# A change to a kernel

A Trainium2 kernel in raw Bass. Each change is traced through the code before it is run; then its result is given, and at the end why.

## The inputs

From the reference program:

~~~python
D_MODEL = 1024
BATCH = 1
SEQ = 1024
DEPTH = 1
MIX_WIDTH = D_MODEL
HG_HEADS = 4
HG_DK = 128
HG_DV = 128
HG_KEY_WIDTH = HG_HEADS * HG_DK
HG_VAL_WIDTH = HG_HEADS * HG_DV
HG_CHUNK = 64
ATT_HEADS = 8
ATT_KV_HEADS = 2
ATT_GROUP = ATT_HEADS // ATT_KV_HEADS
ATT_HD = 64
ATT_Q_WIDTH = ATT_HEADS * ATT_HD
ATT_KV_WIDTH = ATT_KV_HEADS * ATT_HD
WINDOW = 128
ATT_BLOCK = 128
HG_COLS = 2 * HG_KEY_WIDTH + 2 * HG_VAL_WIDTH
ATT_COLS = ATT_Q_WIDTH + 2 * ATT_KV_WIDTH
IN_COLS = HG_COLS + ATT_COLS
D_FF = 2816
CONV_W = 3
EPS = 1e-6
POOL_WINDOWS = (2, 4, 8, 16)
N_POOL_GROUPS = len(POOL_WINDOWS)
POOL_GROUP_DIM = D_MODEL // 8
POOL_W = N_POOL_GROUPS * POOL_GROUP_DIM
FOX_HEADS = 8
FOX_HEAD_DIM = 64
FOX_W = FOX_HEADS * FOX_HEAD_DIM
Q_BLOCK = 128
OFF_POOL = 0
OFF_Q = OFF_POOL + POOL_W
OFF_K = OFF_Q + FOX_W
OFF_V = OFF_K + FOX_W
OFF_F = OFF_V + FOX_W
OFF_GP = OFF_F + FOX_HEADS
OFF_GF = OFF_GP + D_MODEL
IN_W = OFF_GF + D_MODEL
N_MEM = 256
X_HEADS = 4
def setup_inputs(seed=0):
    out = dict(first_inputs(seed))
    for name, value in second_inputs(seed + 1).items():
        if name != "x":
            out[name + "_2"] = value
    return out
def setup_inputs(seed=0):
    import zlib
    import numpy as np
    out = dict(_drawn_inputs(seed))
    spreads = {}
    factors = {'b_attn': 3.208,
     'hg_norm_w': 4.715,
     'sinks': 8.0,
     'norm_ffn_w': 3.562,
     'conv_b': 4.933,
     'conv_b_2': 8.0}
    for name, (base, spread) in spreads.items():
        noise = np.random.default_rng([zlib.crc32(name.encode()), seed]).standard_normal(out[name].shape)
        drawn = base * np.exp(spread * noise) if base else spread * noise
        out[name] = __import__('jax').numpy.asarray(drawn.astype(out[name].dtype))
    for name, factor in factors.items():
        out[name] = (out[name] * factor).astype(out[name].dtype)
    return out
~~~

## The kernel

This version passes the check below. Parts that the changes do not touch are left out, as marked.

~~~python
from contextlib import ExitStack
import concourse.bass as bass
from concourse import mybir
F32 = mybir.dt.float32
F32R = mybir.dt.float32r
BF16 = mybir.dt.bfloat16
I32 = mybir.dt.int32
U8 = mybir.dt.uint8
ALU = mybir.AluOpType
ACT = mybir.ActivationFunctionType
AX = mybir.AxisListType
P = 128
T = 1024
D = 1024
KT = D // P
HALF = 512
# ... lines 17 to 19 left out
NBLK = T // P
# ... lines 21 to 23 left out
HG = 4
LEVELS = 7
# ... lines 26 to 34 left out
PCOL = {}
for _t, _rows in enumerate(PARAM_ROWS):
    _at = 0
    for _name, _n in _rows:
# ... lines 39 to 44 stand in the diff
        return w.rearrange("o (k p) n -> p (o k) n", p=P)
    w_in, w_out, w_gate, w_up = (tiles(a[n]) for n in ("w_in", "w_out", "w_gate", "w_up"))
    w_in2, w_up2 = (tiles(a[n]) for n in ("w_in_2", "w_up_2"))
    w_pool, w_fox, w_mix = (tiles(a[n]) for n in ("w_pool_br_2", "w_fox_br_2", "w_mix_out_2"))
    w_xq, w_xkv, w_xo = (tiles(a[n]) for n in ("w_xq_2", "w_xkv_2", "w_xo_2"))
    def cols(w, base, step, n=CH):
        return lambda i: w[:, :, bass.ds(i * step + base, n)]
# ... lines 52 to 83 left out
        for slot, _ in chunks:
            used[slot] += iters
    return out
def program(nc, a, out):
# ... lines 88 to 101 left out
    with ExitStack() as ctx:
        def sb(name, shape, dt=F32):
            return ctx.enter_context(nc.sbuf_tensor(name, shape, dt))
        def sem(name):
            return ctx.enter_context(nc.semaphore(name))
        def dram(name, shape):
            return nc.dram_tensor(name, shape, F32, kind="Internal").ap()
        def two_names(name, shape):
            at = (nc.sbuf_base + 31) // 32 * 32
            t = sb(name, shape, F32R)
# ... lines 112 to 115 left out
        raw = [sb(f"raw{s}", [P, 2048]) for s in range(2)]
# ... lines 117 to 119 left out
        wl = tuple(WL[:, s * 2048:(s + 1) * 2048] for s in range(3))
        wh2f, wl2f = WHf[:, 2 * 2048:3 * 2048], WLf[:, 2 * 2048:3 * 2048]
        SC = sb("SC", [P, 6144])
# ... lines 123 to 129 stand in the diff
        lvl = sb("lvl", [P, LEVELS, P], U8)
        small = sb("small", [P, 104])
        natural = sb("natural", [P, 32])
# ... lines 133 to 141 left out
        PS = ctx.enter_context(nc.psum_tensor("PS", [P, 8, HALF], F32))
        def pair(n):
            return PS[:, 2 * n:2 * n + 2, :].rearrange("p b n -> p (b n)")
        def sc(at, n):
            return SC[:, at:at + n]
        def half(h):
            return slice(h * HALF, (h + 1) * HALF)
        def pc(name, j=0):
            t, at, _ = PCOL[name]
# ... lines 151 to 157 left out
        v1 = dram("v1", (T, 512))
# ... lines 159 to 165 left out
        mv = dram("mv", (MEM, 512))
        act_rows = dram("act_rows", (DFF, T))
        raw_loaded = [sem(f"raw_loaded{s}") for s in range(3)]
# ... lines 169 to 175 stand in the diff
        passed = {e.engine: sem(f"passed_{n}") for n, e in (("act", nc.scalar), ("dve", nc.vector), ("pool", nc.gpsimd), ("sp", nc.sync))}
        shared = {}
        class Count:
            def __init__(self, semaphore, base):
                self.sem, self.base = semaphore, base
            def __call__(self, value):
                return self.sem, self.base + value
        def counter(name, total):
            if name not in shared:
                shared[name] = [sem(name), 0]
            semaphore, base = shared[name]
            shared[name][1] += total
            return Count(semaphore, base)
# ... lines 189 to 226 left out
        class Enter(Stage):
# ... lines 228 to 238 left out
            def load(self, sp, q):
                sp.dma_start(XN[:, 2 * q:2 * q + 2, :], a["x"].rearrange("o (b p) n -> p (o b) n", p=P)[:, 2 * q:2 * q + 2, :])\
                  .then_inc(self.x_loaded[q].sem, 16)
            def load_memory(self, sp):
                sp.dma_start(MN, a["mem_2"].rearrange("o (b p) n -> p (o b) n", p=P)).then_inc(mem_loaded.sem, 16)
            def turned(self, h, k):
# ... lines 245 to 259 left out
            def scalar(self, act):
                prow = PR.rearrange("p (t n) -> p t n", t=4)
                act.wait_ge(consts_ready, 1)
                for t, names in enumerate(PARAM_ROWS):
                    for name, n in names:
                        _, at, _ = PCOL[name]
# ... lines 266 to 289 left out
                act.wait_ge(consts_ready, N_CONSTS)
                for h in range(2):
# ... lines 292 to 297 left out
                    for b in (4 * h + 2, 4 * h + 3):
                        act.activation(XN[:, b, :], XN[:, b, :], ACT.Copy, scale=natural[:, 20 + b:21 + b]).then_inc(self.by_act.sem, 1)
# ... lines 300 to 333 left out
            def tensor(self, pe):
                pe.wait_ge(consts_ready, N_CONSTS)
                self.raw_tiles(pe, 0, range(KT))
                pe.wait_ge(*self.prm_loaded(16 * (N_PARAM_DMAS + 2)))
                for t in range(4):
                    pe.transpose(PS[:, 6, t * P:(t + 1) * P], PR[:, t * P:(t + 1) * P], ident[:])
# ... lines 340 to 351 left out
            def vector(self, dve):
                n = [0]
                def done(ins):
                    n[0] += 1
# ... lines 356 to 375 stand in the diff
                    dve.wait_ge(*self.rs(h + 1))
                    for b in (4 * h, 4 * h + 1):
                        dve.tensor_scalar(XN[:, b, :], XN[:, b, :], natural[:, 20 + b:21 + b], None, ALU.mult).then_inc(self.by_dve.sem, 1)
                def low(h):
                    for k in range(KT):
                        dve.wait_ge(*self.hi[h](k + 1))
                        dve.scalar_tensor_tensor(out=UL[:, k, half(h)], in0=PS[:, self.bank(h, k), :], scalar=pc("norm_mix_w", k),
                                                 in1=UH[:, k, half(h)].bitcast(F32), op0=ALU.mult, op1=ALU.subtract).then_inc(self.lo[h].sem, 1)
                raw(0, range(KT))
                dve.wait_ge(*self.p_full(1))
                done(dve.tensor_copy(prm[:].rearrange("p t n -> p (t n)"), PS[:, 6, :]))
# ... lines 387 to 390 left out
                low(0)
# ... lines 392 to 395 left out
                _, at, _ = PCOL["lb_logits"]
# ... lines 397 to 411 left out
        class HalfNorm:
# ... lines 413 to 418 left out
                def s(what, total):
                    return [counter(f"half_{what}{h}", total) for h in range(2)]
# ... lines 421 to 529 left out
            def add(self, dve, h, k):
# ... lines 531 to 572 left out
            def low(self, dve, h, k):
# ... lines 574 to 652 left out
        class FFN(Stage):
            GROUPS = FG - 1
# ... lines 655 to 712 left out
            def halves(self, g):
                return (0, 1) if g < 2 else (1, 0)
# ... lines 715 to 770 left out
            def taps(self, g, f, col0):
                def col(name, base):
                    t, at, _ = PCOL[name]
# ... lines 774 to 888 left out
            def scalar(self, act):
# ... lines 890 to 908 left out
                def gate_tap(g, f):
                    _, _, w2, b = self.taps(g, f, 0)
# ... lines 911 to 917 left out
                def up_taps(g):
                    if not self.second:
                        return
                    for f in self.halves(g):
                        _, _, w2, b = self.taps(g, f, 22)
# ... lines 923 to 1007 left out
            def vector(self, dve):
# ... lines 1009 to 1050 left out
                def gate(g, f):
                    w0, w1, _, _ = self.taps(g, f, 0)
                    older(self.g[f], self.tokens_of(0, f), w0, w1, self.tap, self.at(g, f), self.c1, self.c2)
                def up_conv(g, f):
                    w0, w1, _, _ = self.taps(g, f, 22)
# ... lines 1056 to 1188 left out
            def sync(self, sp):
# ... lines 1190 to 1212 left out
                def load_acts(n):
                    last = 2 * self.GROUPS - 1
# ... lines 1215 to 1267 left out
            def gpsimd(self, pool):
                def units(c):
# ... lines 1270 to 1277 left out
                    def low(j):
# ... lines 1279 to 1292 left out
                def rows(n):
# ... lines 1294 to 1301 left out
                    for j in range(5):
# ... lines 1303 to 1305 left out
                        if j:
                            cols = slice((j - 1) * HALF, j * HALF)
                            pool.wait_ge(*self.rows_hi(4 * n + j))
                            ins = pool.tensor_tensor(wl[slot][:, cols], raw[n % 2][:, cols], wh[slot][:, cols].bitcast(F32), ALU.subtract)
# ... lines 1310 to 1316 left out
        class First(Stage):
# ... lines 1318 to 1333 left out
            def setup(self):
                c = counter
                n = sum(self.parts(what) for what, _, _, _ in self.CHUNKS)
# ... lines 1337 to 1341 left out
                release("in1_fq", 1, self.h_full, 4, 0)
                at = 0
                for what, _, seg, pos in self.CHUNKS:
                    at += self.parts(what)
                    release(seg, pos, self.q_full, at, 0)
                self.m_full, self.m_hi, self.m_lo = c("half_acc1", KT), c("half_hi0", KT), c("half_lo0", KT)
                per_head = {"f_loaded": 16, "q_loaded": 16, "v_loaded": 16, "g_loaded": 16, "fk": 2, "scan": 8, "dd": 14, "ex": 7, "mr": 7, "pl": 8, "pr": 8, "e0": 2}
                def s(what):
                    return c("hgrn_" + what, HG * per_head.get(what, 1))
                self.f_loaded, self.q_loaded, self.v_loaded, self.g_loaded = s("f_loaded"), s("q_loaded"), s("v_loaded"), s("g_loaded")
                self.fk, self.lnf, self.scan = s("fk"), s("lnf"), s("scan")
# ... lines 1353 to 1364 stand in the diff
                self.F = self.E[1]
                self.R = self.S
                self.ends = sm[:, 0:NBLK]
                self.g, self.f = aHf[:, 0, :], aHf[:, 1, :]
                self.level = [PS[:, 4, :], PS[:, 5, :]]
# ... lines 1370 to 1377 left out
                self.wK = [self.KE, self.KET]
                self.wV = self.E[0]
                self.vz = aLf[:, 1, :]
# ... lines 1381 to 1386 stand in the diff
                        if h == 0:
                            pe.wait_ge(w_ready[pos], use("in1_fq", pos, 0) + 2)
                        H, L = weights(pos, KT)
# ... lines 1390 to 1395 left out
            def products(self, pe):
                n = 0
                for what, _, seg, pos in self.CHUNKS:
# ... lines 1399 to 1444 left out
            def sums(self, pe, h):
                pe.wait_ge(*self.sq(h + 1))
                pe.wait_ge(*self.kc(h + 1))
                if h == HG - 1:
                    pe.wait_ge(*self.wV_ready(1))
                for x in range(2):
                    mm = pe.matmul(pair(1)[:, half(x)], ones[:], self.o[:, half(x)], start=True, stop=True)
                mm.then_inc(self.ss.sem, 1)
            def head_step(self, pe, h, p):
                def c(t, n):
                    return t[:, n * P:(n + 1) * P]
                if p == 0:
                    pe.wait_ge(*self.fk(h * 2 + 2))
                    pe.wait_ge(*self.q_loaded(h * 16 + 16))
                    if h:
                        pe.wait_ge(*self.kc(h))
                    else:
                        pe.wait_ge(*self.m_lo(KT))
                    for n in range(NBLK):
                        mm = pe.matmul(c(pair(1), n), c(self.k, n), c(self.q, n), start=True, stop=True)
# ... lines 1465 to 1477 stand in the diff
                    self.sums(pe, h - 1)
                if p == 3:
                    pe.wait_ge(*self.ke(h + 1))
                    pe.wait_ge(*(self.l2(h) if h else self.pr(1)))
                    for n in range(NBLK):
# ... lines 1483 to 1492 stand in the diff
                if p == 8:
                    pe.wait_ge(*self.pr(h * 8 + 8))
                    pe.wait_ge(*self.st(h * 7 + 7))
                    pe.wait_ge(*self.q0(h + 1))
                    for n in range(NBLK):
                        mm = pe.matmul(c(pair(3), n), c(self.v, n), c(self.ST, n), start=True, stop=n == 0)
                        if n:
                            mm = pe.matmul(c(pair(3), n), c(self.S, n), c(self.Q0, n), start=False, stop=True)
                    mm.then_inc(self.oo.sem, 1)
            SPREAD = 3
            def scores_at(self, u):
                return pair(2) if u <= self.SPREAD else pair(2 * (u % 2))
            def window_keys(self, b):
                return (0, 1) if b == 0 else (b - 1, 2)
            def turn_values(self, pe):
                pe.wait_ge(*self.vz_done)
                pe.wait_ge(*self.kc(HG))
                for n in range(NBLK):
                    mm = pe.transpose(pair(1)[:, n * P:(n + 1) * P], self.vz[:, n * P:(n + 1) * P], ident[:])
                mm.then_inc(self.wV_turned.sem, 1)
            def window(self, pe, products):
                def scores(u):
                    g, b = u // 8, u % 8
                    k0, nk = self.window_keys(b)
                    if b == 0:
                        pe.wait_ge(*self.w_loaded[g](64))
                    if u == 0:
                        pe.wait_ge(*self.pr(HG * 8))
# ... lines 1521 to 1526 left out
                    for i in range(4):
                        r, t = i // 2, i % 2
                        rows = slice(r * 64, (r + 1) * 64)
# ... lines 1530 to 1532 left out
                def turn(u):
                    k0, nk = self.window_keys(u % 8)
# ... lines 1535 to 1540 left out
                def values(u):
                    g, b = u // 8, u % 8
                    k0, nk = self.window_keys(b)
# ... lines 1544 to 1580 left out
            def scalar(self, act):
# ... lines 1582 to 1587 left out
                for j, (z, func, scale) in enumerate(((zf1, ACT.Sigmoid, 1.0), (zf1, ACT.Sigmoid, 1.0), (zq1, ACT.Copy, HG_SCALE), (zq1, ACT.Copy, HG_SCALE))):
# ... lines 1589 to 1591 left out
                    act.activation(sc(j * T, T), pair(j), func, scale=scale).then_inc(self.h_done.sem, 1)
                    act.wait_ge(*self.h_done(j + 1))
                    store(j, z[(j % 2) * P:(j % 2 + 1) * P, :], sc(j * T, T), "ffqq"[j] + str(j % 2))
                def evacuations():
                    n, tile = 0, 0
                    for what, i, seg, pos in self.CHUNKS:
                        for part in range(self.parts(what)):
# ... lines 1599 to 1625 left out
                            if what in ("mk", "mv") or not first:
                                act.wait_ge(*self.q_done(n))
                                rows = slice(f * P, (f + 1) * P)
                                vt = v1.rearrange("(t p) n -> p t n", p=P)
                                if what in ("f", "g", "q", "a"):
                                    store(j, {"f": zf1, "g": zg1, "q": zq1, "a": aq1}[what][rows, :], z, what + str(f))
                                elif what == "v":
                                    store(j, vt[:, 2 * part - 2:2 * part + 2, i * CH:(i + 1) * CH], z.rearrange("p (t n) -> p t n", t=4), f"v{i}{part // 2}")
# ... lines 1634 to 1641 left out
                def load(dst, src, loaded, *names):
                    for name in names:
                        act.wait_ge(*stored[name])
                    act.dma_start(dst, src).then_inc(loaded.sem, 16)
                def load_rows(dst, src, h, loaded, what):
                    load(dst, src[h * P:(h + 1) * P, :], loaded, what + str(h))
                def load_values(h):
                    load(self.v.rearrange("p (c n) -> p c n", c=NBLK), v1.rearrange("(c p) n -> p c n", p=P)[:, :, h * P:(h + 1) * P],
                         self.v_loaded, f"v{h // 2}0", f"v{h // 2}1")
                def logarithm(h):
                    act.wait_ge(*self.fk(h * 2 + 1))
                    act.wait_ge(*(self.mr(h * LEVELS) if h else self.fk(2)))
                    act.activation(self.E[0], self.F if h else self.E[0], ACT.Ln).then_inc(self.lnf.sem, 1)
                evacuated = evacuations()
                for n in range(self.AHEAD):
                    if n == 1:
                        for k in range(KT):
# ... lines 1659 to 1661 left out
                            act.activation(UM[0][:, k, :], self.memory_tile(k), ACT.Copy, scale=pc("mem_g_2", k)).then_inc(self.m_hi.sem, 1)
                    if n == 2:
                        load(self.KE, zf1[0:P, :], self.f_loaded, "f0")
                        load_rows(self.q, zq1, 0, self.q_loaded, "q")
# ... lines 1666 to 1674 left out
                def squares(h):
# ... lines 1676 to 1678 left out
                    act.activation(self.o, pair(3), ACT.Square).then_inc(self.sq.sem, 1)
                def log_of_sums(h):
                    act.wait_ge(*self.ss(h + 1))
                    act.activation(self.R, pair(1), ACT.Ln, bias=eps, scale=1.0 / P).then_inc(self.l2.sem, 1)
# ... lines 1683 to 1685 left out
                def head_step(h, p):
                    def decay(l):
                        act.wait_ge(*self.dd(h * 14 + 2 * (l + 1)))
                        act.activation(self.E[l % 2], self.E[l % 2], ACT.Exp).then_inc(self.ex.sem, 1)
                    if p == 0:
# ... lines 1691 to 1694 left out
                        act.wait_ge(*self.scan(h * 8 + 8))
                        act.activation(self.ends.rearrange("p (n t) -> p n t", t=1),
                                       self.b.rearrange("p (n t) -> p n t", n=NBLK)[:, :, P - 1:P], ACT.Exp).then_inc(self.e0.sem, 1)
                        act.activation(self.Q0, self.b, ACT.Exp).then_inc(self.e0.sem, 1)
                        act.wait_ge(*self.de(h + 1))
                        act.activation(self.KE, self.KE, ACT.Exp).then_inc(self.ee.sem, 1)
                    if p == 1:
                        decay(1)
                        if h + 1 < HG:
                            act.wait_ge(*self.fk(h * 2 + 2))
                            load_rows(self.f, zf1, h + 1, self.f_loaded, "f")
# ... lines 1706 to 1709 left out
                        decay(2)
                    if p == 3:
                        decay(3)
# ... lines 1713 to 1718 stand in the diff
                            act.wait_ge(*self.n2(h))
                            act.dma_start(o1[(h - 1) * P:h * P, :], self.o).then_inc(self.o_stored.sem, 16)
                        load_rows(self.g, zg1, h, self.g_loaded, "g")
# ... lines 1722 to 1724 left out
                    if p == 7 and h + 1 < HG:
                        act.wait_ge(*self.mr(h * LEVELS + LEVELS))
                        act.wait_ge(*self.q0(h + 1))
                        load_rows(self.q, zq1, h + 1, self.q_loaded, "q")
                    if h == HG - 1:
# ... lines 1730 to 1735 left out
                        if p == 8:
                            act.wait_ge(*self.mr(HG * LEVELS))
# ... lines 1738 to 1740 left out
                            act.activation(self.wV, pair(1), ACT.Copy).then_inc(self.wV_ready.sem, 1)
# ... lines 1742 to 1753 left out
                last = HG - 1
# ... lines 1755 to 1764 left out
                def turned(u):
# ... lines 1766 to 1771 left out
                    act.activation(sc((3 + u % 2) * T, n), pair(1)[:, 0:n], ACT.Copy).then_inc(self.pt_done.sem, 1)
                def high(u):
                    g, b = u // 8, u % 8
                    act.wait_ge(*self.wo_full(u + 1))
                    act.activation(UH[:, 4 + 2 * g:6 + 2 * g, b * P:(b + 1) * P], PS[:, 6 + u % 2, 0:CH].rearrange("p (t n) -> p t n", t=2),
                                   ACT.Copy).then_inc(self.wo_hi.sem, 1)
                for t in range(16 + 4):
# ... lines 1779 to 1784 left out
                    if t in self.HEADS_AT:
                        h = self.HEADS_AT.index(t)
                        act.wait_ge(*self.o_loaded(16))
                        act.activation(UH[:, h, :], ULf[:, h, :], ACT.Copy).then_inc(self.o_hi.sem, 1)
                    if t == 1:
                        root(last)
                    if t == 4:
                        act.wait_ge(*self.n2(HG))
                        act.activation(UH[:, last, :], self.o, ACT.Copy).then_inc(self.hi.sem, 1)
                    if t == 0:
                        log_of_sums(last)
                    if t < self.SPREAD:
                        next(evacuated)
                    if t == self.SPREAD:
                        load_queries(2)
                        load_queries(3)
                        act.wait_ge(*self.o_stored(16 * last))
                        act.dma_start(ULf[:, 0:last, :], o1.rearrange("(k p) t -> p k t", p=P)).then_inc(self.o_loaded.sem, 16)
            def columns(self, what, u):
                return sm[:, what * 8 + (u % 2) * 4:what * 8 + (u % 2) * 4 + 4]
            def vector(self, dve):
                for k in range(KT):
                    dve.wait_ge(*self.m_hi(k + 1))
                    dve.scalar_tensor_tensor(out=UM[1][:, k, :], in0=self.memory_tile(k), scalar=pc("mem_g_2", k), in1=UM[0][:, k, :].bitcast(F32),
                                             op0=ALU.mult, op1=ALU.subtract).then_inc(self.m_lo.sem, 1)
# ... lines 1810 to 1815 stand in the diff
                                             op0=ALU.mult, op1=ALU.mult).then_inc(self.n1.sem, 1)
                def gated(h):
                    dve.wait_ge(*self.n1(h + 1))
                    dve.wait_ge(*self.g_loaded(h * 16 + 16))
                    dve.tensor_tensor(self.o, self.o, self.g, ALU.mult).then_inc(self.n2.sem, 1)
                def head_step(h, p):
                    def exponents(l):
                        m = 64 >> l
                        b0, b1 = halves(self.b, m)
                        e0, e1 = halves(self.E[l % 2], m)
                        ref = b0[:, :, m - 1:m].to_broadcast([P, T // (2 * m), m])
                        if l >= 2:
                            dve.wait_ge(*self.mr(h * LEVELS + (l - 1)))
                        dve.tensor_tensor(e0, ref, b0, ALU.subtract).then_inc(self.dd.sem, 1)
# ... lines 1830 to 1853 stand in the diff
                            dve.wait_ge(*self.mr(h * LEVELS))
# ... lines 1855 to 1861 stand in the diff
                            s = slice(n * P, (n + 1) * P)
                            dve.tensor_tensor_scan(self.b[:, s], ones[:], self.E[0][:, s], 0.0, ALU.mult, ALU.add).then_inc(self.scan.sem, 1)
# ... lines 1864 to 1871 stand in the diff
                    if p == 1:
# ... lines 1873 to 1881 stand in the diff
                        decayed(p - 1)
                    if 2 <= p:
                        placed(p - 2)
                    if p == 2:
                        dve.wait_ge(*self.ee(h + 1))
                        dve.tensor_tensor(self.KE, self.k, self.KE, ALU.mult).then_inc(self.ke.sem, 1)
                        dve.wait_ge(*self.e0(h * 2 + 2))
# ... lines 1889 to 1895 left out
                    if p == 7:
                        dve.wait_ge(*self.kv(h + 1))
                        for n in range(NBLK - 1):
                            s0, s1 = slice(n * P, (n + 1) * P), slice((n + 1) * P, (n + 2) * P)
                            if n == 0:
                                dve.tensor_copy(self.S[:, s1], pair(3)[:, s0]).then_inc(self.st.sem, 1)
                            else:
                                dve.wait_ge(*self.st(h * 7 + n))
                                dve.scalar_tensor_tensor(out=self.S[:, s1], in0=self.S[:, s0], scalar=self.ends[:, n:n + 1],
                                                         in1=pair(3)[:, s0], op0=ALU.mult, op1=ALU.add).then_inc(self.st.sem, 1)
# ... lines 1906 to 1909 left out
                def maximum(u):
# ... lines 1911 to 1929 left out
                    dve.tensor_tensor(pairs(es), pairs(nm), by_parity(psink), ALU.add).then_inc(self.m_ready.sem, 1)
                def divide(u):
# ... lines 1932 to 1934 left out
                    dve.tensor_tensor(den, den, es, ALU.add).then_inc(self.p_ready.sem, 1)
# ... lines 1936 to 1942 left out
                def low(u):
# ... lines 1944 to 1946 left out
                    dve.tensor_tensor(t, PS[:, 6 + u % 2, 0:CH].rearrange("p (t n) -> p t n", t=2),
                                      UH[:, 4 + 2 * g:6 + 2 * g, b * P:(b + 1) * P].bitcast(F32), ALU.subtract).then_inc(self.wo_lo.sem, 1)
                last = HG - 1
                for t in range(16 + 4):
# ... lines 1951 to 1958 left out
                    if t == 5:
                        dve.wait_ge(*self.hi(1))
                        dve.tensor_tensor(UL[:, last, :], self.o, UH[:, last, :].bitcast(F32), ALU.subtract).then_inc(self.lo.sem, 1)
# ... lines 1962 to 1967 left out
        class Second(Stage):
# ... lines 1969 to 2100 left out
            def scores(self, pe, u):
# ... lines 2102 to 2111 left out
                for c in range(0, n, HALF):
                    e = min(c + HALF, n)
                    for r in range(2):
                        rows = slice(r * 64, (r + 1) * 64)
# ... lines 2116 to 2171 left out
            def scalar(self, act):
# ... lines 2173 to 2228 left out
                def turned(u, i):
# ... lines 2230 to 2292 left out
            def load(self, act, j):
                s = j % 2
                act.dma_start(self.Q[s], zqk[j * P:(j + 1) * P, :]).then_inc(self.loaded[s].sem, 16)
                act.dma_start(self.K[s], zqk[(4 + j) * P:(5 + j) * P, :]).then_inc(self.loaded[s].sem, 16)
                for r in range(2):
                    act.dma_start(self.bias[s][r], fnc[2 * j + r, :].partition_broadcast(P)).then_inc(self.loaded[s].sem, 16)
            def vector(self, dve):
# ... lines 2300 to 2312 left out
                def done(ins):
                    n[0] += 1
                    ins.then_inc(self.pool_steps.sem, 1)
                    dve.wait_ge(*self.pool_steps(n[0]))
# ... lines 2317 to 2332 left out
                def turned(u, i):
# ... lines 2334 to 2372 left out
        class Branches(Stage):
# ... lines 2374 to 2378 left out
                def s(what, n):
                    return self.count(what, n)
# ... lines 2381 to 2410 left out
            def load(self, act, n):
                i, pos, f = n // 8, n // 4 % 2, n % 4
                if n >= 4:
                    act.wait_ge(*(self.free(n - 3) if (n - 4) // 4 % 2 == 0 else self.used((n - 4) // 8 * 4 + f + 1)))
                if n == 0:
                    act.wait_ge(*self.second.o_full(32))
                    for j in range(2):
                        act.wait_ge(*self.second.zst[j](16 * 18))
                act.dma_start(sc(f * T, T), zgate[i * HALF + pos * D + f * P:i * HALF + pos * D + (f + 1) * P, :]).then_inc(self.loaded[f].sem, 16)
# ... lines 2420 to 2441 left out
            def vector(self, dve):
                second = self.second
                def low(k):
# ... lines 2445 to 2462 left out
        class Chain(Stage):
# ... lines 2464 to 2648 left out
            def scalar(self, act):
# ... lines 2650 to 2685 left out
                def turned(g):
# ... lines 2687 to 2748 left out
            def vector(self, dve):
# ... lines 2750 to 2782 left out
                def turned(g):
# ... lines 2784 to 2787 left out
                def low(g):
# ... lines 2789 to 2854 left out
        class Closing:
# ... lines 2856 to 2904 left out
            def finish(self, dve, b):
                dve.wait_ge(*self.rstd_ready(b + 1))
                dve.wait_ge(*self.ffn.y_free(2 * b + 2))
                if b == 0:
                    dve.wait_ge(*self.turned_act(NBLK))
                    dve.wait_ge(*self.turned_dve(NBLK))
                r = (UHf, ULf)[b // 4][:, 2 * (b % 4):2 * (b % 4) + 2, half(0)]
                x = XT[:, b, :].rearrange("p (a n) -> p a n", a=2)
                for i in ((0, 1) if b == 7 else (slice(0, 2),)):
                    dve.scalar_tensor_tensor(out=x[:, i], in0=x[:, i], scalar=natural[:, 16 + b:17 + b], in1=r[:, i], op0=ALU.mult, op1=ALU.add)\
                       .then_inc(self.done.sem, 1)
            def store(self, sp):
                for b in range(NBLK):
                    for i, at in enumerate((half(0), half(1)) if b == 7 else (slice(0, T),)):
                        sp.wait_ge(*self.done(b + i + 1))
                        sp.dma_start(out[b * P:(b + 1) * P, at], XT[:, b, at]).then_inc(self.st[(b + i) % 4].sem, 16)
                for j in range(4):
                    sp.wait_ge(*self.st[j](48 if j == 0 else 32))
# ... lines 2923 to 2941 left out
        def _(sp):
# ... lines 2943 to 2970 left out
        def _(pool):
            n = 0
            def const(ins):
                ins.then_inc(consts_ready, 1)
            prow = ULf[:, 7, half(1)]
            const(pool.memset(prow, 0.0))
            for s in range(3):
                pool.sem_inc(w_ready[s], 1)
            const(pool.memset(ident[:], 0.0))
            const(pool.memset(ones[:], 1.0))
            const(pool.memset(bmask[:].rearrange("p a n -> p (a n)"), 0.0))
            const(pool.memset(eps, EPS))
# ... lines 2983 to 2991 stand in the diff
                                     pattern=[[1, P]], channel_multiplier=-1))
            const(pool.affine_select(out=bmask[:, 1, :], in_=bmask[:, 1, :], compare_op=ALU.is_ge, fill=NEG, base=0,
# ... lines 2994 to 2999 stand in the diff
                    for pos, (slot, src) in enumerate(chunks):
                        ap = src(i)
# ... lines 3002 to 3011 left out
                        for j in range(5):
# ... lines 3013 to 3015 left out
                            if j:
                                cols = slice((j - 1) * n, j * n)
                                pool.wait_ge(hi_done[slot], u * 4 + j)
                                low = pool.tensor_tensor(wl[slot][:, cols], raw[slot % 2][:, cols], wh[slot][:, cols].bitcast(F32), ALU.subtract)
                        low.then_inc(w_ready[slot], 1)
# ... lines 3021 to 3037 left out
        def _(pe):
            run(pe, "tensor", pe_stage)
        @block.scalar
        def _(act):
            run(act, "scalar", act_stage)
        @block.vector
        def _(dve):
# ... lines 3045 to 3059 left out
~~~

## The check

Each version is built for the chip and then run in the instruction-level simulator with its race detector on. The run must end, and the outputs must be finite and agree with the reference within bounds. A version can fail by a data race, a semaphore race, a deadlock, NaN or inf, wrong values, a read of memory that it has not written, or a refusal by the build. The simulator fills memory that was never written with NaN and refuses most reads of bytes that still belong to an earlier tile.

## Change 1, to the kernel above

~~~diff
--- before.py
+++ after.py
@@ -39,6 +39,7 @@
         PCOL[_name] = (_t, _at, _n)
         _at += _n
 N_CONSTS = 28
+N_MASK_STEPS = 3
 N_PARAM_DMAS = sum(len(r) for r in PARAM_ROWS)
 def weight_segments(a):
     def tiles(w):
@@ -123,7 +124,8 @@
         aH, aHf = two_names("aH", [P, 2, T])
         aL, aLf = two_names("aL", [P, 2, T])
         prm = sb("prm", [P, 4, P])
-        ident = sb("ident", [P, P])
+        both_ident = sb("both_ident", [P, 2 * P])
+        ident, turned_ident = both_ident[:, 0:P], both_ident[:, P:2 * P]
         ones = sb("ones", [P, P])
         bmask = sb("bmask", [P, 3, P], BF16)
         identb = sb("identb", [P, P], BF16)
@@ -169,7 +171,7 @@
         hi_done = [sem(f"hi_done{s}") for s in range(3)]
         w_ready = [sem(f"w_ready{s}") for s in range(3)]
         pe_stage, act_stage, dve_stage = sem("pe_stage"), sem("act_stage"), sem("dve_stage")
-        consts_ready = sem("consts_ready")
+        consts_ready, masks_ready = sem("consts_ready"), sem("masks_ready")
         released = {}
         def release(seg, pos, counter, first, each):
             released[seg, pos] = (counter, first, each)
@@ -356,20 +358,10 @@
                     ins.then_inc(self.v.sem, 1)
                     dve.wait_ge(*self.v(n[0]))
                 dve.wait_ge(consts_ready, N_CONSTS)
-                at = aLf[:, 1, :]
-                si, ti, xi = (at[:, j * P:(j + 1) * P].bitcast(I32) for j in range(3))
-                xf, tri, lm = (at[:, j * P:(j + 1) * P] for j in range(3, 6))
-                done(dve.tensor_tensor(xi, si, ti, ALU.bitwise_xor))
-                done(dve.tensor_copy(xf, xi))
-                done(dve.tensor_tensor(tri, ti, si, ALU.is_gt))
-                done(dve.tensor_tensor(xf, xf, tri, ALU.mult))
-                for l in range(LEVELS):
-                    m = float(1 << l)
-                    done(dve.tensor_scalar(tri, xf, m, None, ALU.is_ge))
-                    done(dve.scalar_tensor_tensor(out=lm, in0=xf, scalar=2 * m, in1=tri, op0=ALU.is_lt, op1=ALU.mult))
-                    done(dve.tensor_copy(lvl[:, l, :], lm))
                 def raw(h, ks):
                     for k in ks:
+                        if h == 1 and k == 0:
+                            dve.wait_ge(masks_ready, N_MASK_STEPS + 1)
                         dve.wait_ge(*self.raw_full(KT * h + k + 1))
                         dve.tensor_copy(self.turned(h, k), PS[:, self.raw_bank(h, k), :]).then_inc(self.raw_done.sem, 1)
                 def scale(h):
@@ -1353,12 +1345,15 @@
                 self.dd, self.ex, self.mr, self.pl, self.pr = s("dd"), s("ex"), s("mr"), s("pl"), s("pr")
                 self.e0, self.q0, self.de, self.ke, self.ee = s("e0"), s("q0"), s("de"), s("ke"), s("ee")
                 self.tk, self.kc, self.kv, self.st, self.oo = s("tk"), s("kc"), s("kv"), s("st"), s("oo")
+                self.vt, self.vc = s("vt"), s("vc")
                 self.sq, self.ss, self.l2, self.r2, self.n1, self.n2, self.hi, self.lo = (
                     s(x) for x in ("sq", "ss", "l2", "r2", "n1", "n2", "hi", "lo"))
                 self.o_stored, self.o_loaded = s("o_stored"), s("o_loaded")
                 def x(j):
                     return XTf[:, j * T:(j + 1) * T]
                 self.q, self.v, self.b, self.k, self.KE, self.KET, self.o = (x(j) for j in range(7))
+                self.v_odd = self.v.rearrange("p (c a n) -> p c a n", a=2, n=P)[:, :, 1, :]
+                self.vt_bank = PS[:, 6, :].rearrange("p (c n) -> p c n", n=P)
                 self.E = [x(7), sc(T, T)]
                 self.M = [sc(5 * T, T), sc(2 * T, T)]
                 self.ST, self.Q0, self.S = sc(0, T), sc(3 * T, T), sc(4 * T, T)
@@ -1381,6 +1376,10 @@
                 self.vz_done = self.q_done(36)
                 self.wP = [self.E[1], self.M[1], self.ST]
                 self.wPT = [[sc((3 + j) * T + i * HALF, HALF) for i in range(2)] for j in range(2)]
+            def lower(self, l):
+                return self.M[l % 2][:, 0:HALF]
+            def upper(self, l):
+                return self.M[l % 2][:, HALF:T]
             def first_tiles(self, pe):
                 for h in range(2):
                     for pos in range(2):
@@ -1465,13 +1464,11 @@
                     mm.then_inc(self.pl.sem, 1)
                 if 1 <= p <= LEVELS:
                     l = p - 1
-                    m = 64 >> l
                     pe.wait_ge(*self.mr(h * LEVELS + (l + 1)))
                     if l >= 2:
                         pe.wait_ge(*self.pr(h * 8 + l))
-                    for n in range(NBLK):
-                        upper = c(self.M[l % 2], n).rearrange("p (g h m) -> p g h m", h=2, m=m)[:, :, 1, :]
-                        mm = pe.matmul(self.level[l % 2][:, n * 64:(n + 1) * 64], c(self.M[l % 2], n), upper, start=True, stop=True)
+                    for i in range(NBLK // 2):
+                        mm = pe.matmul(c(self.level[l % 2], i), c(self.lower(l), i), c(self.upper(l), i), start=True, stop=True)
                     mm.then_inc(self.pl.sem, 1)
                 if p == 1 and h:
                     pe.wait_ge(*self.pr(h * 8 + 1))
@@ -1483,10 +1480,13 @@
                         mm = pe.transpose(c(pair(1), n), c(self.KE, n), ident[:])
                     mm.then_inc(self.tk.sem, 1)
                 if p == 4:
-                    pe.wait_ge(*self.kc(h + 1))
                     pe.wait_ge(*self.v_loaded(h * 16 + 16))
                     if h:
                         pe.wait_ge(*self.n1(h))
+                    pe.matmul(self.vt_bank, turned_ident, self.v_odd, start=True, stop=True).then_inc(self.vt.sem, 1)
+                if p == 5:
+                    pe.wait_ge(*self.kc(h + 1))
+                    pe.wait_ge(*self.vc(h + 1))
                     for n in range(NBLK):
                         mm = pe.matmul(c(pair(3), n), c(self.KET, n), c(self.v, n), start=True, stop=True)
                     mm.then_inc(self.kv.sem, 1)
@@ -1713,6 +1713,8 @@
                     if p == 4:
                         act.wait_ge(*self.tk(h + 1))
                         act.activation(self.KET, pair(1), ACT.Copy).then_inc(self.kc.sem, 1)
+                        act.wait_ge(*self.vt(h + 1))
+                        act.activation(self.v_odd, self.vt_bank, ACT.Copy).then_inc(self.vc.sem, 1)
                         decay(4)
                     if p == 5:
                         if h:
@@ -1810,6 +1812,10 @@
                 def halves(t, m):
                     v = t.rearrange("p (n h m) -> p n h m", h=2, m=m)
                     return v[:, :, 0, :], v[:, :, 1, :]
+                def evens(t):
+                    return t.rearrange("p (n t) -> p n t", n=NBLK)[:, 0::2, :]
+                def odds(t):
+                    return t.rearrange("p (n t) -> p n t", n=NBLK)[:, 1::2, :]
                 def normed(h):
                     dve.wait_ge(*self.r2(h + 1))
                     dve.scalar_tensor_tensor(out=self.o, in0=pair(3), scalar=pc("hg_norm_w"), in1=self.R,
@@ -1830,24 +1836,25 @@
                         dve.tensor_tensor(e1, b1, ref, ALU.subtract).then_inc(self.dd.sem, 1)
                     def decayed(l):
                         m = 64 >> l
-                        e0, e1 = halves(self.E[l % 2], m)
-                        m0, m1 = halves(self.M[l % 2], m)
-                        k0, _ = halves(self.k, m)
+                        _, e1 = halves(self.E[l % 2], m)
                         _, q1 = halves(self.q, m)
+                        k, e0 = (t.rearrange("p (i a g h m) -> p i a g h m", a=2, h=2, m=m, i=NBLK // 2) for t in (self.k, self.E[l % 2]))
+                        low = self.lower(l).rearrange("p (i g h m) -> p i g h m", h=2, m=m, i=NBLK // 2)
                         dve.wait_ge(*self.ex(h * LEVELS + (l + 1)))
                         if l >= 2:
                             dve.wait_ge(*self.pl(h * 8 + l))
-                        dve.tensor_tensor(m0, k0, e0, ALU.mult)
-                        dve.tensor_tensor(m1, q1, e1, ALU.mult).then_inc(self.mr.sem, 1)
+                        dve.tensor_tensor(low[:, :, :, 0, :], k[:, :, 0, :, 0, :], e0[:, :, 0, :, 0, :], ALU.mult)
+                        dve.tensor_tensor(low[:, :, :, 1, :], k[:, :, 1, :, 1, :], e0[:, :, 1, ::-1, 0, ::-1], ALU.mult)
+                        dve.tensor_tensor(self.upper(l).rearrange("p (n m) -> p n m", m=m), q1, e1, ALU.mult).then_inc(self.mr.sem, 1)
                     def placed(l):
                         m = 64 >> l
-                        g = P // (2 * m)
+                        n, g = NBLK // 2, P // m
                         dve.wait_ge(*self.pl(h * 8 + (l + 2)))
                         dve.wait_ge(*self.pr(h * 8 + (l + 1)))
-                        mask = lvl[:, 6 - l:7 - l, :].rearrange("p o (g h m) -> p o g h m", h=2, m=m)[:, :, :, 1, :]
-                        st = self.ST.rearrange("p (n g h m) -> p n g h m", n=NBLK, h=2, m=m)[:, :, :, 1, :]
-                        dve.copy_predicated(st, mask.to_broadcast([P, NBLK, g, m]),
-                                            self.level[l % 2].rearrange("p (n g m) -> p n g m", n=NBLK, m=m)).then_inc(self.pr.sem, 1)
+                        mask = lvl[:, l, 0:g].rearrange("p (o g z) -> p o g z", o=1, z=1)
+                        st = self.ST.rearrange("p (n g h m) -> p n g h m", n=n, h=2, m=m)[:, :, :, 1, :]
+                        dve.copy_predicated(st, mask.to_broadcast([P, n, g, m]),
+                                            self.level[l % 2].rearrange("p (n g m) -> p n g m", n=n, m=m)).then_inc(self.pr.sem, 1)
                     if p == 0:
                         dve.wait_ge(*self.f_loaded(h * 16 + 16))
                         if h:
@@ -1855,7 +1862,8 @@
                         F = self.F if h else self.E[0]
                         dve.tensor_scalar(F, self.f if h else self.KE, omlb[:, h:h + 1], lb[:, h:h + 1], ALU.mult, ALU.add).then_inc(self.fk.sem, 1)
                         dve.wait_ge(*self.fk(h * 2 + 1))
-                        dve.tensor_scalar(self.k, F, -1.0, 1.0, ALU.mult, ALU.add).then_inc(self.fk.sem, 1)
+                        dve.tensor_scalar(evens(self.k), evens(F), -1.0, 1.0, ALU.mult, ALU.add)
+                        dve.tensor_scalar(odds(self.k), odds(F)[:, :, ::-1], -1.0, 1.0, ALU.mult, ALU.add).then_inc(self.fk.sem, 1)
                         dve.wait_ge(*self.fk(h * 2 + 2))
                         dve.wait_ge(*self.lnf(h + 1))
                         for n in range(NBLK):
@@ -1864,8 +1872,9 @@
                         dve.wait_ge(*self.scan(h * 8 + 8))
                         exponents(0)
                         bc = self.b.rearrange("p (n t) -> p n t", n=NBLK)
-                        dve.tensor_tensor(self.KE.rearrange("p (n t) -> p n t", n=NBLK),
-                                          bc[:, :, P - 1:P].to_broadcast([P, NBLK, P]), bc, ALU.subtract).then_inc(self.de.sem, 1)
+                        last = bc[:, :, P - 1:P].to_broadcast([P, NBLK, P])
+                        dve.tensor_tensor(evens(self.KE), last[:, 0::2], evens(self.b), ALU.subtract)
+                        dve.tensor_tensor(odds(self.KE), last[:, 1::2], odds(self.b)[:, :, ::-1], ALU.subtract).then_inc(self.de.sem, 1)
                         if h == 0:
                             dve.wait_ge(*self.v_loaded(16))
                         exponents(1)
@@ -1873,9 +1882,9 @@
                         dve.wait_ge(*self.pl(h * 8 + 1))
                         if h:
                             dve.wait_ge(*self.oo(h))
-                        dve.tensor_tensor(self.ST.rearrange("p (n t) -> p n t", n=NBLK),
-                                          pair(1).rearrange("p (n t) -> p n t", n=NBLK),
-                                          ident[:].rearrange("p (o t) -> p o t", o=1).to_broadcast([P, NBLK, P]), ALU.mult).then_inc(self.pr.sem, 1)
+                        n = NBLK // 2
+                        dve.tensor_tensor(self.ST.rearrange("p (n t) -> p n t", n=n), pair(1).rearrange("p (n t) -> p n t", n=n),
+                                          both_ident[:].rearrange("p (o t) -> p o t", o=1).to_broadcast([P, n, 2 * P]), ALU.mult).then_inc(self.pr.sem, 1)
                         if h == 0:
                             dve.wait_ge(*self.q_loaded(16))
                     if 1 <= p <= LEVELS:
@@ -2983,9 +2992,10 @@
             const(pool.memset(eps_squared, EPS * EPS))
             for t in range(16):
                 const(pool.memset(invt[:, t:t + 1], 1.0 / (t + 1)))
-            const(pool.iota(aLf[:, 1, 0:P].bitcast(I32), pattern=[[0, P]], base=0, channel_multiplier=1))
-            const(pool.iota(aLf[:, 1, P:2 * P].bitcast(I32), pattern=[[1, P]], base=0, channel_multiplier=0))
+            const(pool.memset(turned_ident, 0.0))
             pool.wait_ge(consts_ready, 23)
+            const(pool.affine_select(out=turned_ident, in_=turned_ident, compare_op=ALU.not_equal, fill=1.0, base=1 - P,
+                                     pattern=[[1, P]], channel_multiplier=1))
             const(pool.affine_select(out=ident[:], in_=ident[:], compare_op=ALU.not_equal, fill=1.0, base=0,
                                      pattern=[[-1, P]], channel_multiplier=1))
             const(pool.affine_select(out=bmask[:, 0, :], in_=bmask[:, 0, :], compare_op=ALU.is_gt, fill=NEG, base=0,
@@ -2994,6 +3004,21 @@
                                      pattern=[[-1, P]], channel_multiplier=1))
             pool.wait_ge(consts_ready, 26)
             const(pool.tensor_copy(identb[:], ident[:]))
+            masks = aLf[:, 1, 0:LEVELS * P]
+            pool.memset(masks, 1.0).then_inc(masks_ready, 1)
+            pool.wait_ge(masks_ready, 1)
+            for last in range(2):
+                for l in range(LEVELS):
+                    m, g = 64 >> l, 1 << l
+                    for turned in range(2):
+                        at = masks[:, l * P + turned * g:l * P + (turned + 1) * g]
+                        sign = -1 if last else 1
+                        row = pool.affine_select(out=at, in_=at, compare_op=ALU.is_ge, fill=0.0,
+                                                 base=sign * (P - 1) * turned + (m - 1) * last, pattern=[[-2 * m * sign, g]],
+                                                 channel_multiplier=sign * (1 - 2 * turned))
+                row.then_inc(masks_ready, 1)
+                pool.wait_ge(masks_ready, last + 2)
+            pool.tensor_copy(lvl[:].rearrange("p l n -> p (l n)"), masks).then_inc(masks_ready, 1)
             held = {}
             for seg, (iters, chunks) in segments.items():
                 def body(i, first=False):
~~~

### Trace

1. Hunks in order.
 - `N_MASK_STEPS = 3` is a new constant.
 - `both_ident` [P, 256] replaces `ident` [P, 128]; `ident` and `turned_ident` are its halves.
 - `masks_ready` is a new semaphore.
 - The DVE mask building goes; `raw(1, 0)` waits for `masks_ready` 4.
 - First gains `vt`, `vc`, `v_odd`, `vt_bank` (PSUM bank 6), and `lower`/`upper` halves of `M`.
 - PE: four level matmuls over block pairs, a turning matmul at p 4, `kv` at p 5.
 - ACT: at p 4 a copy of bank 6 into `v_odd`.
 - DVE: `k` and `KE` of odd blocks are written reversed; `decayed`, `placed` and the diagonal change layout.
 - Pool: the iotas go, `turned_ident` and the masks are built.

2. Does `N_CONSTS = 28` still add up? Printed before the wait: prow, ident, ones, bmask, eps (5), `eps_squared` (6), 16 `invt` (22), the `turned_ident` memset (23). Then `pool.wait_ge(consts_ready, 23)` covers all of them. Four selects make 27 and `identb` 28. Formerly two iotas and three selects gave the same. At wait 26 the `ident` select is increment 25. The counts agree.

3. Is `turned_ident` right? The select keeps 0 where 1 - 128 + p + j is nonzero and fills 1 at p + j = 127: the anti-diagonal. It starts from a memset covered by wait 23, and PE and DVE wait for 28.

4. Masks. The memset takes `masks_ready` to 1, `last` = 0 gives 2, `last` = 1 gives 3, the copy gives 4 = `N_MASK_STEPS + 1`. Only the final select of each pass increments. Can an earlier select of that pass be unfinished? Each Q7 core starts the next instruction only after its share of the current one, and an instruction completes on all eight cores, so the last one finishing covers the others. Every select works in place on its own partitions.

5. Mask values, column G.
 - Not turned: `last` = 0 keeps p - 2mG >= 0; `last` = 1 keeps m - 1 + 2mG - p >= 0. Rows 2mG to 2mG + m - 1.
 - Turned: 127 - p - 2mG >= 0, then p - 127 + m - 1 + 2mG >= 0. The same range for 127 - p.
 Level 0 (m 64, g 1) uses columns 0 and 1; level 3 (m 8, g 8) uses 16; level 6 (m 1, g 64) uses all 128. `placed` reads `lvl[:, l, 0:P // m]`, the same counts. Bytes past them hold 1 and are not read.

6. The mask scratch is `aLf[:, 1, 0:896]`; the removed DVE code used 0:768. Could another writer meet it while Pool is at work? The printed later use is `vz`, in First. In Enter, `turned` is left out; the wait before `raw(1, 0)` orders DVE there and those that follow DVE. No printed line writes it earlier. Pool needs only its own increments of `consts_ready` and `masks_ready` to finish, so the wait cannot form a cycle. `lvl` is read by DVE after that wait, in its own order.

7. Layout of the scores. Odd blocks store `k` at r = 127 - s. Lower half of group G in s becomes the h = 1 half of group Gtot - 1 - G in r. `k[:, :, 1, :, 1, :]` at (g, j) is token 2m(Gtot - 1 - g) + m - 1 - j, and `e0[:, :, 1, ::-1, 0, ::-1]` at (g, j) is the same token. They go to `low[:, :, :, 1, :]`, column 2mg + m + j = r. Even blocks go to column 2mg + j = s. The 128 columns of a pair fill exactly.

8. `upper` is 512 columns, 64 per block, so slice i holds blocks 2i and 2i+1. The matmul writes [128, 128] at i*128 of one bank: 4 x 128 = 512 fp32, one bank. Column groups run even (Gtot), then odd (Gtot), the order of the mask. Cross products of even with odd are masked off because even columns permit only h = 0 rows. `st` with n 4 has 256 // (2m) = P // m groups. Shapes [P, 4, P // m, m] match at m 64, 8 and 1.

9. Diagonal: scores of an odd block have row r and column t, so the wanted element is r = 127 - t, given by `turned_ident`. `both_ident` over 256 columns, broadcast four times, matches even then odd.

10. `KE` for odd blocks is last minus reversed `b`, multiplied later by reversed `k`. Its transpose has reversed rows, so `v` must too. `matmul(vt_bank, turned_ident, v_odd)` reverses partitions, 4 x 128 columns into bank 6, one bank. ACT copies it back after `vt`. `kv` at p 5 and `oo` at p 8 both follow `vc`. The sums over s are then unchanged.

11. Unsignalled first instructions: the even half of `k`, the even half of `KE`, two of the three multiplies. Each is followed on DVE by one that increments; VectorE is strict FIFO per the Trainium skill's TensorE page and the next op starts after the pipe empties, so the second's completion covers the first's. Their outputs are disjoint and none reads another's output. Totals stay: `fk` 2, `de` 1, `mr` 7 per head.

12. Bank 6 at p 4 without the former `kc(h+1)` wait. Earlier ACT reads: for h = 0, PE has passed `mr(4)`, which follows `ex(4)`, issued by ACT in `decay(3)` after its earlier work. For h > 0, `n1(h)` follows DVE's read of `pair(3)`, and `squares` precedes through `sq`. The next write of bank 6, `kv`, waits for `vc`. `level` uses banks 4 and 5. No collision shows.

13. Does ACT's wait on `vt` make a cycle? ACT p 4 needs PE p 4: `mr(h*7+4)` from `decayed(3)`, fed by ACT `decay(3)` at p 3; `pr(h*8+3)` from `placed(1)`; `v_loaded`; and `n1(h)` for h > 0. `n1` needs `r2` from ACT. ACT at p 5 begins with `n2(h)`, so its root comes before, and p 3 and p 4 are printed without one: it lies at p 2 or earlier. DVE's call of `normed` is in left-out lines. At p 3 or 4 it runs before `decayed(4)`; at p 5, after `decayed(4)`, it would wait on ACT's `decay(4)`, which is behind `vt`. The deciding line is left out, so this stays a residual risk.

14. `KET` is read one step later. The next head's ACT write waits for `tk`, which PE issues after that `kv`. DVE's `kv` wait at p 7 comes after p 5. The loads over `wK` in the last head are left out.

15. Legality: fp32 operands throughout, no Pool access to PSUM, at most one PSUM input per DVE op, three free dimensions, steps of -1 within signed encodings. Space grows by 512 bytes per partition. Printed large buffers: XT 32768, UH and UL 65536, the three 2048-column slots of WH and WL 49152, raw 16384, SC 24576, aH and aL 16384: 204800. Printed small ones with the new identity: 2048 + 1024 + 512 + 768 + 256 + 896 + 416 + 128 = 6048. Together 210848 for these, against about 212992 with a 16 KiB DMA scratch. Some declarations are left out, so the total is not final. Three semaphores are added; their total is not printed.

16. In `head_step`, `last` is now a local name, assigned before its printed uses at p 0; the outer `last = HG - 1` is used outside it in the printed lines.

17. Weighing: reversal, masks, counts and orderings agree. The riskiest new access is the write of `v_odd` in place, closed by `act.wait_ge(*self.vt(h + 1))` before it and `pe.wait_ge(*self.vc(h + 1))` after it. The remaining doubts are the unseen place of `normed`, unseen users of the scratch, and space. The forecast is a pass.

Verdict before the run: it passes the check (chance of passing: 80 in 100).

### Result

The version passed the check. It also gave the right result on a Trainium2 chip.

## Why change 1 passed

A near version failed with a data race:

~~~text
RaceCondition: Single-core race (core 0)
READ(both_ident) without proper synchronization with prior op WRITE(both_ident) which is Pool instruction #27, but this READ is only synchronized with Pool instructions through #26.
Prior Instruction I-774 :  PL Memset out=[dt.float32@both_ident_set+128:[[256, 128], [1, 128]]] mode=Const constant=0  update:S[consts_ready]++1
Current Instruction I-776 :  PL TensorScalarAffineSelect out=[dt.float32@both_ident_set+128:[[256, 128], [1, 128]]] in=[R[Pool_val_1065353216_777], dt.float32@both_ident_set+128:[[256, 128], [1, 128]]] base=-127 pattern=[[1, 128]] channel_multiplier=1 compare_op=AluOpType.not_equal fill_value=nan  update:S[consts_ready]++1
~~~

From that version to this one (the hunks that bear on the fault; 7 others are left out):

~~~diff
--- before.py
+++ after.py
@@ -2988,5 +2994,5 @@
                 const(pool.memset(invt[:, t:t + 1], 1.0 / (t + 1)))
             const(pool.memset(turned_ident, 0.0))
-            pool.wait_ge(consts_ready, 22)
+            pool.wait_ge(consts_ready, 23)
             const(pool.affine_select(out=turned_ident, in_=turned_ident, compare_op=ALU.not_equal, fill=1.0, base=1 - P,
                                      pattern=[[1, P]], channel_multiplier=1))
~~~

The easiest place to break was the Pool setup of `turned_ident`: a memset, then an `affine_select` that reads and rewrites the same 128 columns. Issue order on Pool is not taken as an order by the checker; its message calls such a read one "without proper synchronization". The line that supplies it is `pool.wait_ge(consts_ready, 23)`. The increments before it are five memsets (`prow`, `ident`, `ones`, `bmask`, `eps`), `eps_squared`, 16 of `invt` and `turned_ident`: 5 + 1 + 16 + 1 = 23, so the wait covers the last memset.

The near version has `pool.wait_ge(consts_ready, 22)`, one short. The message names the pair: I-774, the memset of `both_ident` at +128, and I-776, the select over the same bytes. It says that synchronization reaches only Pool instruction #26 and the write is #27. That rule comes from the message; the count comes from the code.

The 7 hunks left out are not shown, so what else differs in the near version cannot be read here; its run stopped at the race. In the passing version `vt` and `vc` order the turning matmul, the copy into `v_odd` and the later `kv` reads.

The trace in hindsight. The forecast was right. Step 2 decided it: its recount to 23 closes the very pair in the near version's message. Step 11 is false in "the next op starts after the pipe empties": the Trainium skill's VectorE page says that an op that is not held starts earlier, and that the DRAIN is no visibility fence; the disjoint outputs and the strict FIFO queue are what remains of the argument. Step 15 says "Printed large buffers", but the declarations of `XT`, `UH`, `UL`, `WH` and `WL` are left out, so 210848 rests partly on inferred shapes. Its "fp32 operands throughout" is also false: `lvl` is declared `U8`, Pool's `tensor_copy` writes it and `copy_predicated` reads it as its mask. Steps 6, 13 and 14 rested on left-out lines. The pass settles their doubts for this version: the place of `normed` makes no deadlock, the mask scratch meets no race, and space and semaphores fit.

To carry over. When setup instructions are swapped under a counting semaphore, recount the increments up to each wait and check that the wait's value includes the write which the next instruction reads, on the same Pool queue too.
